# A change to a kernel

A Trainium2 kernel in Tile for eight cores. Each change is traced through the code before it is run; then its result is given, and at the end why.

## The inputs

From the reference program:

~~~python
D_MODEL = 1024
BATCH = 1
SEQ = 256
DEPTH = 2
PLE_DIM = 256
D_FF = 2752
M_HEADS = 4
M_HEAD_DIM = 256
M_WIDTH = M_HEADS * M_HEAD_DIM
M_CHUNK = 64
CONV_K = 4
A_Q_HEADS = 16
A_KV_HEADS = 4
A_HEAD_DIM = 64
A_GROUP = A_Q_HEADS // A_KV_HEADS
A_WIDTH = A_Q_HEADS * A_HEAD_DIM
A_KV_WIDTH = A_KV_HEADS * A_HEAD_DIM
WINDOW = 128
A_BLOCK = 128
EPS = 1e-6
N_IN = 4 * M_WIDTH + 2 * M_HEADS + A_WIDTH + 2 * A_KV_WIDTH + 2 * D_MODEL
kernel_name = "hybrid_mlstm_swa_macaron_ple"
_drawn_inputs = setup_float32
def setup_float32(seed: int = 0) -> dict:
    key = jax.random.key(0)
    ks = jax.random.split(key, 32)
    def w(k, fan_in, fan_out, scale=1.0):
        return jax.random.normal(k, (DEPTH, fan_in, fan_out), jnp.float32) * (scale * fan_in ** -0.5)
    def gain(k, n):
        return 1.0 + 0.05 * jax.random.normal(k, (DEPTH, n), jnp.float32)
    f_bias = jnp.linspace(3.0, 6.0, M_HEADS, dtype=jnp.float32)[None, :] + 0.1 * jax.random.normal(ks[10], (DEPTH, M_HEADS), jnp.float32)
    return {
        "x": jax.random.normal(ks[0], (BATCH, SEQ, D_MODEL), jnp.float32),
        "p": jax.random.normal(ks[1], (DEPTH, BATCH, SEQ, PLE_DIM), jnp.float32),
        "ffn1_norm": gain(ks[2], D_MODEL),
        "ffn1_w_gate": w(ks[3], D_MODEL, D_FF),
        "ffn1_w_up": w(ks[4], D_MODEL, D_FF),
        "ffn1_w_down": w(ks[5], D_FF, D_MODEL, 0.5),
        "mix_norm": gain(ks[6], D_MODEL),
        "w_in": w(ks[7], D_MODEL, N_IN),
        "m_conv_w": jax.random.normal(ks[8], (DEPTH, CONV_K, 2 * M_WIDTH), jnp.float32) * (CONV_K ** -0.5),
        "m_conv_b": 0.02 * jax.random.normal(ks[9], (DEPTH, 2 * M_WIDTH), jnp.float32),
        "m_igate_b": 0.1 * jax.random.normal(ks[11], (DEPTH, M_HEADS), jnp.float32),
        "m_fgate_b": f_bias,
        "m_out_norm": gain(ks[12], M_WIDTH),
        "a_q_norm": gain(ks[13], A_HEAD_DIM),
        "a_k_norm": gain(ks[14], A_HEAD_DIM),
        "a_sinks": 0.5 * jax.random.normal(ks[15], (DEPTH, A_Q_HEADS), jnp.float32),
        "w_branch_m": w(ks[16], M_WIDTH, D_MODEL),
        "w_branch_a": w(ks[17], A_WIDTH, D_MODEL),
        "w_out": w(ks[18], D_MODEL, D_MODEL, 0.5),
        "ffn2_norm": gain(ks[19], D_MODEL),
        "ffn2_w_gate": w(ks[20], D_MODEL, D_FF),
        "ffn2_w_up": w(ks[21], D_MODEL, D_FF),
        "ffn2_w_down": w(ks[22], D_FF, D_MODEL, 0.5),
        "ple_norm": gain(ks[23], D_MODEL),
        "ple_gate_w": w(ks[24], D_MODEL, D_MODEL),
        "ple_proj_w": w(ks[25], PLE_DIM, D_MODEL, 0.5),
    }
def setup_float32(seed=0):
    import zlib
    import numpy as np
    out = dict(_drawn_inputs(seed))
    spreads = {}
    factors = {'ffn1_norm': 3.786,
     'mix_norm': 3.174,
     'm_conv_b': 46.192,
     'm_igate_b': 200.0,
     'm_out_norm': 5.676,
     'a_q_norm': 8.0,
     'a_k_norm': 8.0,
     'a_sinks': 56.852,
     'ffn2_norm': 4.157,
     'ple_norm': 37.663}
    for name, (base, spread) in spreads.items():
        noise = np.random.default_rng([zlib.crc32(name.encode()), seed]).standard_normal(out[name].shape)
        drawn = base * np.exp(spread * noise) if base else spread * noise
        out[name] = __import__('jax').numpy.asarray(drawn.astype(out[name].dtype))
    for name, factor in factors.items():
        out[name] = (out[name] * factor).astype(out[name].dtype)
    return out
def setup_inputs():
    return {k: jnp.asarray(v).astype(jnp.bfloat16) for k, v in setup_float32(0).items()}
~~~

## The kernel

This version passes the check below. Parts that the changes do not touch are left out, as marked.

~~~python
import math
import concourse.bass as bass
from concourse import mybir
BF = mybir.dt.bfloat16
HF = mybir.dt.float16
F32 = mybir.dt.float32
AF = mybir.ActivationFunctionType
ALU = mybir.AluOpType
AX = mybir.AxisListType
GROUP = [list(range(8))]
ALL = ("core_a", "core_b", "hbm")
PAIR = ("core_a", "core_b")
P = 128
T = 256
KC = 8
EPS = 1e-6
HALF = (slice(0, 128), slice(128, 256))
def input_shard_spec():
    return {
        "ffn1_w_gate": (None, None, ALL),
        "ffn1_w_up": (None, None, ALL),
        "ffn1_w_down": (None, ALL, None),
# ... lines 23 to 37 left out
    }
def kernel(tc, ins, outs):
    nc = tc.nc
    pid = nc.sync.partition_id()
    head = nc.sync.snap(pid // 2)
# ... lines 43 to 50 left out
class Kernel:
    def __init__(self, tc, nc, ins, outs, pid, head, cp, wp, xp, kp, pp):
        self.tc, self.nc, self.ins, self.outs = tc, nc, ins, outs
        self.pid, self.head = pid, head
        self.cp, self.wp, self.xp, self.kp, self.pp = cp, wp, xp, kp, pp
    def const(self, name, shape, dt):
        return self.cp.tile(shape, dt, name=name, tag=name)
    def work(self, name, shape, dt, bufs=2):
        if name in ("it", "ft", "ab", "lf", "nm"):
            return self.kp.tile(shape, dt, name=name, tag="rowf", bufs=3)
        if name in ("am", "d2", "hm", "ma", "mm", "tp", "pls", "t1", "gz"):
            return self.kp.tile(shape, dt, name=name, tag="f32", bufs=4)
        if name in ("hb", "ho"):
            return self.kp.tile(shape, dt, name=name, tag={"hb": "hg", "ho": "sq"}[name], bufs=2)
        if name in ("aqk", "ar", "tg", "asq", "qn", "act", "hmb", "ha", "mg", "e2"):
            bufs = 1
        return self.kp.tile(shape, dt, name=name, tag=name, bufs=bufs)
    def psA(self, name, dt=F32, shape=None):
        return self.pp.tile(shape or [P, 512], dt, name=name, tag="A", bufs=4)
    def psB(self, name, dt=F32, shape=None):
        return self.pp.tile(shape or [P, 512], dt, name=name, tag="B", bufs=3)
    def psS(self, name, dt=F32, shape=None):
        return self.pp.tile(shape or [P, 512], dt, name=name, tag="S", bufs=1)
    def run(self):
        nc, tc = self.nc, self.tc
        self.h = self.const("hres", [P, T], F32)
        self.last = None
        self.load_x()
        self.plan()
        self.need("f1", 0)
        self.need("mixif", 0)
        self.need("mixaqk", 0)
        self.small_params()
        self.consts()
        self.pend = []
        self.sem_i = self.hi = self.ai = 0
        self.shared = {}
        with tc.collective(replica_groups=GROUP, shared_outs=self.exchange_tiles(), sems=54) as cc:
            self.cc = cc
            eng = mybir.EngineType
            guard = tc.manual_schedule(engines={eng.PE, eng.Activation, eng.DVE, eng.Pool})
# ... lines 92 to 99 left out
            guard.__exit__(None, None, None)
    def table(self, name):
        self.nc.scalar.preload_act_table_set({"silu": "silu_and_others", "ln": "natural_log_exp_and_others"}[name])
    def mm(self, *a, **k):
        self.last = self.nc.tensor.matmul(*a, **k)
        return self.last
    def warm(self, n):
        if n <= 0:
            return
        pw = self.psS("wm")
        for _ in range(n):
            self.nc.tensor.matmul(pw[:], self.wz[:, 0:P], self.wz[:], start=True, stop=True)
    def emit(self, gate):
        key, cost, fn = self.queue.pop(0)
        d = fn()
        if gate is not None:
            self.tc.add_manual_dep(d.ins, gate.ins.name, mybir.DependencyInfo(mybir.DependencyClass.Sync, mybir.DependencyReason.DATA), reason="weight load pacing")
        return cost
    def pump(self, us):
        self.credit = min(self.credit + us, 2.0)
        while self.queue and self.credit > 0.5 * self.queue[0][1]:
            self.credit -= self.emit(self.last)
    def need(self, nm, L):
        while any(q[0] == (nm, L) for q in self.queue):
            self.emit(self.last)
        return self.W[{"mix": "mix", "pps": "ple"}.get(nm[:3], nm), L]
    def plan(self):
        nc, ins = self.nc, self.ins
        pid, head = self.pid, self.head
        self.W, self.queue, self.credit = {}, [], 0.0
        W = self.W
        def lazy(key, name, shape, bufs=2):
            def get():
                d = W.setdefault(key, {})
                if name not in d:
                    d[name] = self.wtile(name, shape, bufs)
                return d[name]
            return get
        def add(key, cost, out, src):
            self.queue.append((key, cost, lambda: nc.sync.dma_start(out=out(), in_=src())))
        def ffn(L, nm, key):
            key = (key, L)
            wg, wu, wd = lazy(key, "wg", [P, KC, 344]), lazy(key, "wu", [P, KC, 344]), lazy(key, "wd", [P, 3, 1024])
# ... lines 143 to 149 left out
        def mix(L):
            key = ("mix", L)
            win = ins["w_in"]
            def sub(n):
                return ("mix" + n, L)
            def sl(s, t, c0, off, n, cost, ks=(0, 8)):
                add(sub(s), cost, lambda: t()[:, ks[0] : ks[1], c0 : c0 + n], lambda: win[L, :, bass.ds(off, n)].rearrange("(k p) f -> p k f", p=P)[:, ks[0] : ks[1], :])
            t = lazy(key, "wifr", [P, KC, 8])
            add(sub("if"), 0.45, lambda: t()[:], lambda: win[L, :, 4096:4104].rearrange("(k p) f -> p k f", p=P))
            aqk = lazy(key, "waqk", [P, KC, 256])
            sl("aqk", aqk, 0, pid * P + 4104, P, 1.4)
            sl("aqk", aqk, 128, head * 64 + 5128, 64, 0.8)
            v = lazy(key, "wv", [P, KC, 320])
            sl("v", v, 0, pid * P + 2048, P, 1.4)
            sl("v", v, 128, head * 512 + 2176 - pid * P, P, 1.4)
            sl("v", v, 256, head * 64 + 5384, 64, 0.8)
            qk = lazy(key, "wqk", [P, KC, 512])
            for o in range(2):
                for k in (0, 4):
                    sl("qk", qk, o * 256, head * 256 + o * 1024, 256, 0.73, (k, k + 4))
            g = lazy(key, "wgt", [P, KC, 384])
            sl("g", g, 0, pid * P + 3072, P, 1.4)
            b = lazy(key, "wb", [P, 3, KC, P])
            sl("g", g, 256, pid * P + 6664, P, 1.4)
            add(sub("b"), 1.4, lambda: b()[:, 1], lambda: ins["w_branch_a"][L].rearrange("(k p) f -> p k f", p=P))
            sl("g", g, 128, pid * P + 5640, P, 1.4)
            add(sub("b"), 1.4, lambda: b()[:, 0], lambda: ins["w_branch_m"][L].rearrange("(k p) f -> p k f", p=P))
            add(sub("b"), 1.4, lambda: b()[:, 2], lambda: ins["w_out"][L].rearrange("(k p) f -> p k f", p=P))
        def ple(L):
            key = ("ple", L)
            wg, wp, pn = lazy(key, "wpg", [P, KC, P]), lazy(key, "wpp", [P, 2, P]), lazy(key, "pn", [P, 2, T])
            kp = ("pps", L)
            add(kp, 0.4, lambda: pn()[:], lambda: ins["p"][L, 0].rearrange("(a p) f -> p a f", p=P))
            add(kp, 0.4, lambda: wp()[:], lambda: ins["ple_proj_w"][L].rearrange("(k p) f -> p k f", p=P))
            return lambda: add(key, 1.4, lambda: wg()[:], lambda: ins["ple_gate_w"][L].rearrange("(k p) f -> p k f", p=P))
        for L in range(2):
# ... lines 186 to 189 left out
            rest()
    def share(self, L, name, shape, dt, init=None, bufs=1):
        key = (L, name)
        if key not in self.shared:
            t = self.work(name, shape, dt, bufs=bufs)
            if init is not None:
                init(t)
            self.shared[key] = t
        return self.shared[key]
    def consts(self):
        nc = self.nc
        self.identf = self.const("identf", [P, P], F32)
# ... lines 202 to 211 left out
        self.inv_d = self.const("inv_d", [8, 1], BF)
# ... lines 213 to 217 left out
        self.nhalf = self.const("nhalf", [P, 2], F32)
        nc.vector.memset(self.nhalf[:], -0.5)
        self.epsc = self.const("epsc", [P, 1], F32)
        nc.vector.memset(self.epsc[:], EPS)
        self.inv8 = self.const("inv8", [8, P], BF)
# ... lines 223 to 229 left out
        self.onerow = self.const("onerow", [1, T], F32)
# ... lines 231 to 244 left out
    def exchange_tiles(self):
        xp = self.xp
        n = 3
        self.hT = [xp.tile([P, KC, T], HF, name=f"hT{i}", tag=f"hT{i}") for i in range(n)]
        self.st = [xp.tile([8, T], BF, name=f"st{i}", tag=f"st{i}") for i in range(n)]
        self.a2a = [xp.tile([P, KC, T], HF, name=f"a2a{i}", tag=f"a2a{i}") for i in range(2)]
        self.hmG = xp.tile([P, KC, T], HF, name="hmG", tag="hmG")
        self.haG = xp.tile([P, KC, T], HF, name="haG", tag="haG")
        self.mgG = xp.tile([P, KC, T], HF, name="mgG", tag="mgG")
        self.outG = xp.tile([P, 2, KC, P], BF, name="outG", tag="outG")
        return [t[:] for t in [*self.hT, *self.st, *self.a2a, self.hmG, self.haG, self.mgG, self.outG]]
    def sem(self):
        s = self.cc.sems[self.sem_i]
        self.sem_i += 1
        return s
    def gather(self, dst, src, pat="R p f -> S p R f", **kw):
        s = self.sem()
        kw = kw or {"repeat": pat}
        inc = self.cc.remote_dma_broadcast_einops(dst, src, remote_sem=s, **kw)
        self.cc.wait_inc(s, inc, acquire=[dst])
    def load_x(self):
        nc = self.nc
        x = self.ins["x"]
        self.xa = self.kp.tile([P, 2, 1024], BF, name="xa", tag="dn", bufs=1)
        for a in range(2):
            nc.sync.dma_start(out=self.xa[:, a, :], in_=x[0, a * P : (a + 1) * P, :])
        self.xo = self.const("xo", [P, 2, P], BF)
        self.prow = self.const("prow", [10, P], BF)
        self.frow = self.const("frow", [8, P], BF)
        ins = self.ins
        nc.scalar.dma_start(out=self.frow[:], in_=ins["ffn1_norm"][0].rearrange("(k p) -> k p", p=P))
        self.crow = self.const("crow", [10, 512], BF)
    def small_params(self):
        nc, ins = self.nc, self.ins
        nc.sync.dma_start(out=self.prow[0:2, :], in_=ins["ffn1_norm"][:, bass.ds(self.pid * P, P)])
        nc.sync.dma_start(out=self.xo[:], in_=ins["x"][0, :, bass.ds(self.pid * P, P)].rearrange("(a p) f -> p a f", p=P))
        for o in range(2):
            nc.sync.dma_start(out=self.crow[0:8, o * 256 : (o + 1) * 256], in_=ins["m_conv_w"][:, :, bass.ds(self.head * 256 + o * 1024, 256)].rearrange("l j c -> (l j) c"))
            nc.sync.dma_start(out=self.crow[8:10, o * 256 : (o + 1) * 256], in_=ins["m_conv_b"][:, bass.ds(self.head * 256 + o * 1024, 256)])
    def first_input(self):
        nc = self.nc
        xT = self.xT = self.hT[2]
        self.warm(7)
        self.gf = self.const("gf", [P, 8], F32)
        pw = self.psS("pgf", BF, [P, 8])
        nc.tensor.transpose(pw[:], self.frow[:], self.ident[0:8, 0:8])
        nc.vector.tensor_copy(self.gf[:], pw[:])
        self.xms = self.const("xms", [P, 2], F32)
        self.table("silu")
        junk = self.kp.tile([P, 1024], BF, name="junk", tag="sc", bufs=2)
        for a in range(2):
            nc.scalar.activation(junk[:], self.xa[:, a, :], AF.Square, scale=1.0 / 32, accum_out=self.xms[:, a : a + 1])
        self.param_loads()
        for half in range(2):
            pt = self.psA("xtp", BF, [P, 4, T])
            for a in range(2):
                for k in range(4):
                    kk = half * 4 + k
                    nc.tensor.transpose(pt[:, k, a * P : (a + 1) * P], self.xa[:, a, kk * P : (kk + 1) * P], self.ident[:])
            for k in range(4):
                kk = half * 4 + k
                nc.vector.tensor_scalar(xT[:, kk, :], pt[:, k, :], self.gf[:, kk : kk + 1], None, ALU.mult)
    def param_loads(self):
        nc, ins = self.nc, self.ins
# ... lines 309 to 318 left out
    def param_transposes(self):
        nc = self.nc
        nc.scalar.activation(self.arow[:, 64:128], self.arow[:, 0:64], AF.Copy)
        pw = self.psB("pgp", BF, [P, 16])
        nc.tensor.transpose(pw[:, 0:10], self.prow[:], self.ident[0:10, 0:10])
        nc.tensor.transpose(pw[:, 10:14], self.arow[:], self.ident[0:4, 0:4])
        pc = self.psB("pcw", BF, [P, 4, 16])
        for i in range(4):
            nc.tensor.transpose(pc[:, i, 0:10], self.crow[:, i * P : (i + 1) * P], self.ident[0:10, 0:10])
        pt = self.psB("pt", BF, [P, T])
        for a in range(2):
            nc.tensor.transpose(pt[:, a * P : (a + 1) * P], self.xo[:, a, :], self.ident[:])
        return pw, pc, pt
    def conv_params(self, pw, pc, pt):
        nc = self.nc
        self.gp = self.const("gp", [P, 10], F32)
        nc.vector.tensor_copy(self.gp[:], pw[:, 0:10])
        nc.vector.tensor_copy(self.h[:], pt[:])
        self.ga = self.const("ga", [P, 4], F32)
        nc.vector.tensor_copy(self.ga[:], pw[:, 10:14])
        self.cwp = self.const("cwp", [P, 4, 10], F32)
        nc.vector.tensor_copy(self.cwp[:], pc[:, :, 0:10])
        self.gph = self.const("gph", [P, 8], F32)
        nc.vector.tensor_scalar(self.gph[:], self.gp[:, 0:8], 0.5, None, ALU.mult)
        self.g_mo = self.const("g_mo", [P, 2], F32)
        nc.vector.tensor_scalar(self.g_mo[:], self.gp[:, 8:10], 0.5, None, ALU.mult)
        self.g_aqm = self.const("g_aqm", [P, 2, 2], F32)
        nc.vector.memset(self.g_aqm[:], 0.0)
        for e in range(2):
            es = slice(e * 64, (e + 1) * 64)
            nc.vector.tensor_copy(self.g_aqm[es, :, e], self.ga[es, 0:2])
        self.g_ak = self.ga[:, 2:4]
        self.sink = self.const("sink", [P, 4], F32)
        nc.vector.tensor_copy(self.sink[:], self.sinkb[:])
        self.sink8 = self.const("sink8", [P, 4], F32)
        nc.vector.tensor_scalar(self.sink8[:], self.sink[:], 8.0, None, ALU.mult)
        self.gb = self.const("gb", [1, 4], F32)
        nc.vector.tensor_copy(self.gb[:], self.gbb[:])
    def conv_diag(self, L):
        nc = self.nc
        dg = self.wp.tile([P, 4, 4, P], BF, name="dg", tag="dg", bufs=1)
        for i in range(4):
            for j in range(4):
                nc.vector.tensor_scalar(dg[:, i, j, :], self.ident[:], self.cwp[:, i, 4 * L + j : 4 * L + j + 1], None, ALU.mult)
        return dg
    def wtile(self, name, shape, bufs):
        return self.wp.tile(shape, BF, name=name, tag=name, bufs=bufs)
    def pre_h(self, gi):
        if gi is None:
            return None
        hgp = self.work("hgp", [P, T], F32, bufs=1)
        self.nc.vector.tensor_scalar(hgp[:], self.h[:], self.gp[:, gi : gi + 1], None, ALU.mult)
        return hgp
# ... lines 372 to 387 left out
        ps = self.psS("pst", F32, [1, P])
# ... lines 389 to 392 left out
    def defer(self, x, sq):
        self.pend.append((x, sq))
    def flush(self):
        for x, sq in self.pend:
            self.send_st(x, sq)
        self.pend = []
    def recv(self):
        i = (self.hi - 1) % 3
        return self.hT[i], self.st[i]
    def rstd_col(self, x, st):
        nc = self.nc
        rcol = self.work("rcol", [P, 1], F32, bufs=4)
        vc = self.work("vc", [P, 1], F32)
# ... lines 406 to 412 left out
        return rcol
    def rstd_row(self, x, rcol, R):
        pr = self.psS("pr", F32, [P, P])
        self.mm(pr[:], rcol[:].to_broadcast([P, P]), self.identf[:], start=True, stop=True)
        self.nc.scalar.activation(R[:, HALF[x]], pr[:], AF.Copy)
    def ffn(self, L, nm, gnext):
# ... lines 419 to 425 left out
        a2a = self.a2a[self.ai % 2]
        self.ai += 1
        act = self.work("act", [P, 3, T], HF)
        R = self.work("R", [P, T], F32, 1)
        def pgu(x, m, pg, slot, u):
            mw = 128 if m < 2 else 88
            wt = (wg, wu)[u]
            for k in range(KC):
                self.mm(pg[0:mw, slot, u, :], wt[:, k, m * P : m * P + mw], hT[:, k, HALF[x]], start=(k == 0), stop=(k == 7))
                if k == 0 and u == 0 and (x == 0 or (nm, L) != ("f1", 0)):
                    self.pump(0.0 if x + m == 0 else 1.6)
        def evict(x, m0, n, mw, pg):
            ts = HALF[x]
            rb = R[0:mw, ts][:, None, :].to_broadcast([mw, n, P])
            t1 = self.work("t1", [P, 2, P], F32)
            nc.vector.tensor_tensor(t1[0:mw, 0:n, :], pg[0:mw, 0:n, 0, :], rb, ALU.mult)
            sg = self.work("sg", [P, 2, P], HF)
            nc.scalar.activation(sg[0:mw, 0:n, :], t1[0:mw, 0:n, :], AF.Silu)
            t2 = self.work("t2", [P, 2, P], HF)
            nc.vector.tensor_tensor(t2[0:mw, 0:n, :], pg[0:mw, 0:n, 1, :], rb, ALU.mult)
            nc.vector.tensor_tensor(act[0:mw, m0 : m0 + n, ts], sg[0:mw, 0:n, :], t2[0:mw, 0:n, :], ALU.mult)
        for x in range(2):
# ... lines 448 to 455 left out
            evict(x, 0, 2, P, pg)
            pg = self.psB("pgu", F32, [P, 2, 2, P])
            pgu(x, 2, pg, 0, 0)
            pgu(x, 2, pg, 0, 1)
            evict(x, 2, 1, 88, pg)
        dn = self.work("dn", [P, 2, KC, P], HF, 1)
        for x in range(2):
            ts = HALF[x]
            pd = [self.psA(f"pd{i}", F32, [P, 4, P]) for i in range(2)]
            for m in range(3):
                mw = 128 if m < 2 else 88
                for c in range(KC):
                    self.mm(pd[c // 4][:, c % 4, :], wd[0:mw, m, c * P : (c + 1) * P], act[0:mw, m, ts], start=(m == 0 and c % 4 == 0), stop=(m == 2), skip_group_check=True)
            nc.vector.tensor_copy(dn[:, x, 0:4, :], pd[0][:])
# ... lines 470 to 474 left out
                else:
                    self.conv_params(*tr)
        hgp = self.pre_h(gnext)
        if nm == "f1":
            self.table("ln")
            self.prep_mix(L)
        self.warm(2)
        self.hop("po", lambda x, k: (self.ident[:], a2a[:, k, HALF[x]]), hgp, gnext)
    def hop(self, name, operands, hgp, gnext):
        sq = None
        for x in range(2):
            po = self.psB(name, F32, [P, P])
            for k in range(KC):
                lhs, rhs = operands(x, k)
                self.mm(po[:], lhs, rhs, start=(k == 0), stop=(k == 7))
            sq = self.send_h(x, po[:], hgp, gnext)
            if x == 0:
                self.warm(3)
                self.send_st(0, sq)
        self.defer(1, sq)
    def prep_mix(self, L):
        nc = self.nc
        self.need("mixif", L)
        w = self.need("mixaqk", L)
        w["if"] = self.wtile("wif", [P, KC, 33], 2)
        head = nc.gpsimd.snap(nc.gpsimd.partition_id() // 2)
        nc.gpsimd.memset(w["if"][:], 0.0)
        for i in range(2):
            nc.gpsimd.tensor_copy(w["if"][:, :, 32 * i : 32 * i + 1], w["wifr"][:, :, bass.ds(head + 4 * i, 1)])
        nc.gpsimd.tensor_copy(w["waqk"][:, :, 192:256], w["waqk"][:, :, 128:192])
    def mix(self, L, gnext):
        nc = self.nc
        hT, st = self.recv()
        w = self.need("mixaqk", L)
        Ls = slice(L, L + 1)
        W = lambda n, s, d, b=2: self.work(n, s, d, bufs=b)
        z = W("z", [P, 4, T + 3], HF, 1)
        nc.vector.memset(z[:, :, 0:3], 0.0)
        qk = W("qkT", [P, 4, T], HF, 1)
        v = W("vv", [P, 2, 320], HF, 1)
        kn = W("kn", [P, T], HF, 1)
        rB = W("rB", [1, T], F32, 1)
        rC = W("rC", [1, T], F32, 1)
        rG = W("rG", [1, T], F32, 1)
        cc = W("ccol", [P, 2], F32, 1)
        dg = self.conv_diag(L)
        hgp = self.pre_h(gnext)
        paq = self.psB("paq", F32, [P, 2, T])
        for x in range(2):
            for i in range(2):
                for k in range(KC):
                    self.mm(paq[:, i, HALF[x]], w["waqk"][:, k, i * P : (i + 1) * P], hT[:, k, HALF[x]], start=(k == 0), stop=(k == 7))
                    if k == 0:
                        self.pump(0.8)
                self.flush()
        asq = W("asq", [P, 2, T], BF)
        nc.scalar.activation(asq[:], paq[:], AF.Square)
        pR = self.psS("pR", F32, [P, T])
        self.mm(pR[:], self.inv8[:], st[:], start=True, stop=True)
        R = W("R", [P, T], F32, 1)
        nc.scalar.activation(R[:], pR[:], AF.Ln, bias=self.epsc[:])
        nc.scalar.activation(R[:], R[:], AF.Exp, scale=-0.5)
        pif = self.psB("pif", F32, [33, T])
        for k in range(KC):
            self.mm(pif[:], w["if"][:, k, :], hT[:, k, :], start=(k == 0), stop=(k == 7))
            if k == 0:
                self.pump(1.0)
        ift = W("ift", [33, T], F32, 1)
        nc.vector.tensor_tensor(ift[:], pif[:], R[0:33], ALU.mult)
        ft = W("ft", [1, T], F32)
        nc.vector.tensor_scalar(ft[:], ift[32:33, :], self.gb[:, 2 + L : 3 + L], None, ALU.add)
        pss = self.psA("pss", F32, [P, 2, T])
        for i in range(2):
            self.mm(pss[:, i, :], self.eps8[:], st[:], start=(i == 0), stop=False, skip_group_check=True)
        for i in range(2):
            self.mm(pss[:, i, :], self.blk[:], asq[:, i, :], start=False, stop=True, skip_group_check=True)
        pcol = self.psS("pcol", F32, [P, 2])
        for a in range(2):
            self.mm(pcol[:, a : a + 1], st[:, HALF[a]], self.inv_d[:], start=True, stop=True)
        ar = W("ar", [P, 2, T], F32)
        nc.scalar.activation(ar[:], pss[:], AF.Ln, bias=self.eps2[:])
        nc.scalar.activation(ar[:], ar[:], AF.Exp, scale=-0.5)
        ab = W("ab", [1, T], F32)
        nc.vector.scalar_tensor_tensor(ab[:], ft[:], -1.0, ft[:], ALU.mult, ALU.max)
        nc.scalar.activation(ab[:], ab[:], AF.Exp, scale=-1.0)
        nc.scalar.activation(ab[:], ab[:], AF.Ln, bias=1.0)
        rcol = W("rcol2", [P, 2], F32)
        nc.scalar.activation(rcol[:], pcol[:], AF.Ln, bias=self.epsc[:])
        nc.scalar.activation(rcol[:], rcol[:], AF.Exp, scale=-0.5)
        qn = W("qn", [P, 2, T], HF)
        nc.vector.scalar_tensor_tensor(kn[:], paq[:, 1, :], self.g_ak[:, Ls], ar[:, 1, :], ALU.mult, ALU.mult)
        for e in range(2):
            nc.vector.scalar_tensor_tensor(qn[:, e, :], paq[:, 0, :], self.g_aqm[:, L, e : e + 1], ar[:, 0, :], ALU.mult, ALU.mult)
        lf = W("lf", [1, T], F32)
        nc.vector.scalar_tensor_tensor(lf[:], ft[:], 0.0, ab[:], ALU.min, ALU.subtract)
        nc.vector.tensor_tensor_scan(rB[:], self.onerow[:], lf[:], 0.0, ALU.mult, ALU.add)
        self.need("mixv", L)
        for a in range(2):
            pv = self.psB("pv", F32, [P, 320])
            for k in range(KC):
                self.mm(pv[:], hT[:, k, HALF[a]], w["wv"][:, k, :], start=(k == 0), stop=(k == 7))
                if k == 0:
                    self.pump(2.0)
# ... lines 578 to 589 left out
        def soft(a):
            nk = a + 1
            psc = pscs[a]
            mx = W("mx", [P, 2], F32)
            nc.vector.tensor_reduce(mx[:], psc[:], AX.X, ALU.max)
            cols = slice(2 * L, 2 * L + 2)
            nc.vector.tensor_tensor(mx[:], mx[:], self.sink8[:, cols], ALU.max)
            nmx = W("nmx", [P, 2], F32)
            nc.vector.tensor_scalar(nmx[:], mx[:], -0.125, None, ALU.mult)
            es_ = W("es_", [P, 2], F32)
            nc.vector.tensor_tensor(es_[:], self.sink[:, cols], nmx[:], ALU.add)
            pe = W("pe", [P, 2, nk * P], F32)
            rs = W("rs", [P, 2], F32)
            for e in range(2):
                nc.scalar.activation(pe[:, e, :], psc[:, e, :], AF.Exp, bias=nmx[:, e : e + 1], scale=0.125, accum_out=rs[:, e : e + 1])
            nc.scalar.activation(es_[:], es_[:], AF.Exp)
            scs[a] = (nk, pe, rs, es_)
        pTs = {}
        def probs(a):
            nk, pe, rs, es_ = scs[a]
            nc.vector.tensor_tensor(rs[:], rs[:], es_[:], ALU.add)
            nc.vector.reciprocal(rs[:], rs[:])
            pb = W("pb", [P, 2, nk * P], HF)
            for e in range(2):
                nc.vector.tensor_scalar(pb[:, e, :], pe[:, e, :], rs[:, e : e + 1], None, ALU.mult)
            ptp = self.psS("ptp", HF, [P, 2, 2, P])
            for e in range(2):
                for n in range(nk):
                    nc.tensor.transpose(ptp[:, e, n, :], pb[:, e, n * P : (n + 1) * P], self.identh[:])
            pT = W("pT", [P, 2, 2, P], HF)
            nc.vector.tensor_copy(pT[:, :, 0:nk, :], ptp[:, :, 0:nk, :])
            pTs[a] = (nk, pT)
        pzs = {}
        def qmm(i):
            pz = pzs[i] = self.psB("pz", F32, [P, T])
            for k in range(KC):
                self.mm(pz[:], w["wqk"][:, k, i * P : (i + 1) * P], hT[:, k, :], start=(k == 0), stop=(k == 7))
                if k == 0:
                    self.pump(1.5)
        def zev(i):
            nc.vector.tensor_tensor(z[:, i, 3 : 3 + T], pzs[i][:], R[:], ALU.mult)
        gz = W("gz3", [P, 3, T], HF, 1)
        tg = W("tg", [P, 3, T], HF)
        def gmm(i):
            pg = self.psB("pg3", F32, [P, T])
            for k in range(KC):
                self.mm(pg[:], w["wgt"][:, k, i * P : (i + 1) * P], hT[:, k, :], start=(k == 0), stop=(k == 7))
                if k == 0 and i == 0:
                    self.pump(1.0)
            nc.vector.tensor_tensor(gz[:, i, :], pg[:], R[:], ALU.mult)
        self.need("mixqk", L)
        qmm(0)
        nc.vector.scalar_tensor_tensor(rC[:], ift[0:1, :], self.gb[:, Ls], rB[:], ALU.add, ALU.subtract)
        nc.vector.tensor_tensor_scan(rG[:], self.onerow[:], rC[:], 0.0, ALU.mult, ALU.max)
        soft(0)
        zev(0)
        soft(1)
        qmm(1)
        pG = self.psA("pG", F32, [P, 3, P])
        for i, a in enumerate((0, 1, 1)):
            self.mm(pG[:, i, :], self.mone[:], rG[:, HALF[a]], start=(i == 0), stop=(i == 1), skip_group_check=True)
        for i in (0, 2):
            self.mm(pG[:, i, :], self.ident[:], self.maskT[:], start=False, stop=True, skip_group_check=True)
        pc = self.psS("pc", F32, [P, 2])
        for a in range(2):
            self.mm(pc[:, a : a + 1], rC[:, HALF[a]], self.onerow[:, 0:1], start=True, stop=True)
        nc.vector.tensor_copy(cc[:], pc[:])
        am = W("am3", [P, 3, P], F32, 1)
        zev(1)
        nm = W("nm", [1, T], F32)
        nc.gpsimd.tensor_tensor(nm[:], rB[:], rG[:], ALU.add)
        nc.vector.tensor_scalar(nm[:], nm[:], -28.0, None, ALU.max)
        for i, a in enumerate((0, 0, 1)):
            nc.scalar.activation(am[:, i, :], pG[:, i, :], AF.Exp, bias=cc[:, a : a + 1])
        e2 = W("e2", [1, T], BF)
        nc.scalar.activation(e2[:], nm[:], AF.Exp, scale=-2.0, bias=self.lneps[:])
        self.table("silu")
        qmm(2)
        self.need("mixg", L)
        gmm(0)
        qmm(3)
        probs(0)
        zev(2)
        zev(3)
        for i in range(4):
            pcv = self.psB("pcv", F32, [P, T])
            for j in range(4):
                self.mm(pcv[:], dg[:, i, j, :], z[:, i, j : j + T], start=(j == 0), stop=(j == 3))
            self.pump(1.0)
            nc.scalar.activation(qk[:, i, :], pcv[:], AF.Silu, bias=self.cb(L, i))
        probs(1)
        Pms, hms, sqns, d2s = [], [], [], []
        for x in range(2):
            pS = self.psB("pS", F32, [P, 2, P])
            for j in range(x + 1):
                for d in range(2):
                    self.mm(pS[:, j, :], qk[:, 2 + d, HALF[j]], qk[:, d, HALF[x]], start=(d == 0), stop=(d == 1))
            Pm = W("Pm", [P, 2, P], HF)
            nc.vector.scalar_tensor_tensor(Pm[:, 0 : x + 1, :], pS[:, 0 : x + 1, :], 0.0625, am[:, x : 2 * x + 1, :], ALU.mult, ALU.mult)
            Pms.append(Pm)
        pha = self.psS("pha", F32, [P, T])
        for a in range(2):
            nk, pT = pTs[a]
            for e in range(2):
                for n in range(nk):
                    self.mm(pha[e * 64 : (e + 1) * 64, HALF[a]], v[:, n, 256:320], pT[:, e, n, :], start=(n == 0), stop=(n == nk - 1))
        ha = W("ha", [P, T], HF)
        nc.vector.tensor_copy(ha[:], pha[:])
        self.gather(self.haG[:], ha[:])
        nc.scalar.activation(tg[:, 0, :], gz[:, 0, :], AF.Tanh, scale=0.5)
        self.table("ln")
        nc.vector.tensor_scalar(tg[:, 0, :], tg[:, 0, :], 1.0, None, ALU.add)
        for x in range(2):
            Pm = Pms[x]
            pn = self.psA("pn", F32, [P, 3, P])
            for i in range(3):
                for j in range(x + 1):
# ... lines 707 to 718 left out
        for x in range(2):
# ... lines 720 to 726 left out
            nc.scalar.activation(d2[:], d2[:], AF.Ln)
            nc.scalar.activation(d2[:], d2[:], AF.Exp, scale=-0.5)
        for x in range(2):
            self.hm_out(x, hmb, hms[x], d2s[x])
        self.table("silu")
        gmm(2)
        gmm(1)
        nc.scalar.activation(tg[:, 1:3, :], gz[:, 1:3, :], AF.Tanh, scale=0.5)
        self.need("mixb", L)
        pa = self.psB("pa", F32, [P, T])
        for k in range(KC):
            self.mm(pa[:], w["wb"][:, 1, k, :], self.haG[:, k, :], start=(k == 0), stop=(k == 7))
# ... lines 739 to 753 left out
    def hm_out(self, x, hmb, hm1, d2):
        self.nc.vector.tensor_tensor(hmb[:, x, :], hm1[:], d2[:], ALU.mult)
        self.gather(self.hmG[:, :, HALF[x]], hmb[:, x, :])
    def cb(self, L, i):
        return self.cwp[:, i, 8 + L : 9 + L]
    def ple_proj(self, L):
        nc = self.nc
        w = self.need("pps", L)
        wp, pn = w["wpp"], w["pn"]
        pT = self.kp.tile([P, 2, T], BF, name="plT", tag="asq", bufs=1)
# ... lines 764 to 771 left out
        pls = self.pls = self.kp.tile([P, T], HF, name="plsb", tag="plsb", bufs=1)
        nc.vector.tensor_copy(pls[:], pl[:])
    def ple(self, L, gnext):
# ... lines 775 to 777 left out
        hT, st = self.recv()
        R = self.work("R", [P, T], F32, 1)
# ... lines 780 to 815 left out
~~~

## The check

Each version is built for the chip and then run in the instruction-level simulator with its race detector on. The run must end, and the outputs must be finite and agree with the reference within bounds. A version can fail by a data race, a semaphore race, a deadlock, NaN or inf, wrong values, a read of memory that it has not written, or a refusal by the build. The simulator fills memory that was never written with NaN and refuses most reads of bytes that still belong to an earlier tile. Tile gives a tile its slot at its first write; tiles of one tag take their slots in the order in which the code first writes them, while other ready work may be reordered; a deadlock over slots is found when the kernel is built.

## Change 1, to the kernel above

~~~diff
--- before.py
+++ after.py
@@ -75,6 +75,7 @@
         nc, tc = self.nc, self.tc
         self.h = self.const("hres", [P, T], F32)
         self.last = None
+        self.base = nc.tensor.snap(nc.tensor.partition_id() // 2 * 2)
         self.load_x()
         self.plan()
         self.need("f1", 0)
@@ -85,7 +86,7 @@
         self.pend = []
         self.sem_i = self.hi = self.ai = 0
         self.shared = {}
-        with tc.collective(replica_groups=GROUP, shared_outs=self.exchange_tiles(), sems=54) as cc:
+        with tc.collective(replica_groups=GROUP, shared_outs=self.exchange_tiles(), sems=56) as cc:
             self.cc = cc
             eng = mybir.EngineType
             guard = tc.manual_schedule(engines={eng.PE, eng.Activation, eng.DVE, eng.Pool})
@@ -159,16 +160,15 @@
             aqk = lazy(key, "waqk", [P, KC, 256])
             sl("aqk", aqk, 0, pid * P + 4104, P, 1.4)
             sl("aqk", aqk, 128, head * 64 + 5128, 64, 0.8)
+            qk = lazy(key, "wqk", [P, KC, 256])
+            for o in range(2):
+                sl("qk", qk, o * P, pid * P + o * 1024, P, 1.4)
+            g = lazy(key, "wgt", [P, KC, 384])
+            sl("o", g, 0, pid * P + 3072, P, 1.4)
             v = lazy(key, "wv", [P, KC, 320])
             sl("v", v, 0, pid * P + 2048, P, 1.4)
             sl("v", v, 128, head * 512 + 2176 - pid * P, P, 1.4)
             sl("v", v, 256, head * 64 + 5384, 64, 0.8)
-            qk = lazy(key, "wqk", [P, KC, 512])
-            for o in range(2):
-                for k in (0, 4):
-                    sl("qk", qk, o * 256, head * 256 + o * 1024, 256, 0.73, (k, k + 4))
-            g = lazy(key, "wgt", [P, KC, 384])
-            sl("g", g, 0, pid * P + 3072, P, 1.4)
             b = lazy(key, "wb", [P, 3, KC, P])
             sl("g", g, 256, pid * P + 6664, P, 1.4)
             add(sub("b"), 1.4, lambda: b()[:, 1], lambda: ins["w_branch_a"][L].rearrange("(k p) f -> p k f", p=P))
@@ -251,8 +251,9 @@
         self.hmG = xp.tile([P, KC, T], HF, name="hmG", tag="hmG")
         self.haG = xp.tile([P, KC, T], HF, name="haG", tag="haG")
         self.mgG = xp.tile([P, KC, T], HF, name="mgG", tag="mgG")
+        self.qkG = xp.tile([P, 8, 2, T], HF, name="qkG", tag="qkG")
         self.outG = xp.tile([P, 2, KC, P], BF, name="outG", tag="outG")
-        return [t[:] for t in [*self.hT, *self.st, *self.a2a, self.hmG, self.haG, self.mgG, self.outG]]
+        return [t[:] for t in [*self.hT, *self.st, *self.a2a, self.hmG, self.haG, self.mgG, self.qkG, self.outG]]
     def sem(self):
         s = self.cc.sems[self.sem_i]
         self.sem_i += 1
@@ -273,14 +274,14 @@
         self.frow = self.const("frow", [8, P], BF)
         ins = self.ins
         nc.scalar.dma_start(out=self.frow[:], in_=ins["ffn1_norm"][0].rearrange("(k p) -> k p", p=P))
-        self.crow = self.const("crow", [10, 512], BF)
+        self.crow = self.const("crow", [10, 2 * P], BF)
     def small_params(self):
         nc, ins = self.nc, self.ins
         nc.sync.dma_start(out=self.prow[0:2, :], in_=ins["ffn1_norm"][:, bass.ds(self.pid * P, P)])
         nc.sync.dma_start(out=self.xo[:], in_=ins["x"][0, :, bass.ds(self.pid * P, P)].rearrange("(a p) f -> p a f", p=P))
         for o in range(2):
-            nc.sync.dma_start(out=self.crow[0:8, o * 256 : (o + 1) * 256], in_=ins["m_conv_w"][:, :, bass.ds(self.head * 256 + o * 1024, 256)].rearrange("l j c -> (l j) c"))
-            nc.sync.dma_start(out=self.crow[8:10, o * 256 : (o + 1) * 256], in_=ins["m_conv_b"][:, bass.ds(self.head * 256 + o * 1024, 256)])
+            nc.sync.dma_start(out=self.crow[0:8, o * P : (o + 1) * P], in_=ins["m_conv_w"][:, :, bass.ds(self.pid * P + o * 1024, P)].rearrange("l j c -> (l j) c"))
+            nc.sync.dma_start(out=self.crow[8:10, o * P : (o + 1) * P], in_=ins["m_conv_b"][:, bass.ds(self.pid * P + o * 1024, P)])
     def first_input(self):
         nc = self.nc
         xT = self.xT = self.hT[2]
@@ -322,8 +323,8 @@
         pw = self.psB("pgp", BF, [P, 16])
         nc.tensor.transpose(pw[:, 0:10], self.prow[:], self.ident[0:10, 0:10])
         nc.tensor.transpose(pw[:, 10:14], self.arow[:], self.ident[0:4, 0:4])
-        pc = self.psB("pcw", BF, [P, 4, 16])
-        for i in range(4):
+        pc = self.psB("pcw", BF, [P, 2, 16])
+        for i in range(2):
             nc.tensor.transpose(pc[:, i, 0:10], self.crow[:, i * P : (i + 1) * P], self.ident[0:10, 0:10])
         pt = self.psB("pt", BF, [P, T])
         for a in range(2):
@@ -336,17 +337,12 @@
         nc.vector.tensor_copy(self.h[:], pt[:])
         self.ga = self.const("ga", [P, 4], F32)
         nc.vector.tensor_copy(self.ga[:], pw[:, 10:14])
-        self.cwp = self.const("cwp", [P, 4, 10], F32)
+        self.cwp = self.const("cwp", [P, 2, 10], F32)
         nc.vector.tensor_copy(self.cwp[:], pc[:, :, 0:10])
         self.gph = self.const("gph", [P, 8], F32)
         nc.vector.tensor_scalar(self.gph[:], self.gp[:, 0:8], 0.5, None, ALU.mult)
         self.g_mo = self.const("g_mo", [P, 2], F32)
         nc.vector.tensor_scalar(self.g_mo[:], self.gp[:, 8:10], 0.5, None, ALU.mult)
-        self.g_aqm = self.const("g_aqm", [P, 2, 2], F32)
-        nc.vector.memset(self.g_aqm[:], 0.0)
-        for e in range(2):
-            es = slice(e * 64, (e + 1) * 64)
-            nc.vector.tensor_copy(self.g_aqm[es, :, e], self.ga[es, 0:2])
         self.g_ak = self.ga[:, 2:4]
         self.sink = self.const("sink", [P, 4], F32)
         nc.vector.tensor_copy(self.sink[:], self.sinkb[:])
@@ -356,8 +352,8 @@
         nc.vector.tensor_copy(self.gb[:], self.gbb[:])
     def conv_diag(self, L):
         nc = self.nc
-        dg = self.wp.tile([P, 4, 4, P], BF, name="dg", tag="dg", bufs=1)
-        for i in range(4):
+        dg = self.wp.tile([P, 2, 4, P], BF, name="dg", tag="dg", bufs=1)
+        for i in range(2):
             for j in range(4):
                 nc.vector.tensor_scalar(dg[:, i, j, :], self.ident[:], self.cwp[:, i, 4 * L + j : 4 * L + j + 1], None, ALU.mult)
         return dg
@@ -459,6 +455,8 @@
             pgu(x, 2, pg, 0, 1)
             evict(x, 2, 1, 88, pg)
         dn = self.work("dn", [P, 2, KC, P], HF, 1)
+        if nm == "f1":
+            self.prep_mix(L)
         for x in range(2):
             ts = HALF[x]
             pd = [self.psA(f"pd{i}", F32, [P, 4, P]) for i in range(2)]
@@ -475,9 +473,6 @@
                 else:
                     self.conv_params(*tr)
         hgp = self.pre_h(gnext)
-        if nm == "f1":
-            self.table("ln")
-            self.prep_mix(L)
         self.warm(2)
         self.hop("po", lambda x, k: (self.ident[:], a2a[:, k, HALF[x]]), hgp, gnext)
     def hop(self, name, operands, hgp, gnext):
@@ -496,78 +491,103 @@
         nc = self.nc
         self.need("mixif", L)
         w = self.need("mixaqk", L)
-        w["if"] = self.wtile("wif", [P, KC, 33], 2)
         head = nc.gpsimd.snap(nc.gpsimd.partition_id() // 2)
-        nc.gpsimd.memset(w["if"][:], 0.0)
+        nc.gpsimd.memset(w["waqk"][:, :, 192:256], 0.0)
         for i in range(2):
-            nc.gpsimd.tensor_copy(w["if"][:, :, 32 * i : 32 * i + 1], w["wifr"][:, :, bass.ds(head + 4 * i, 1)])
-        nc.gpsimd.tensor_copy(w["waqk"][:, :, 192:256], w["waqk"][:, :, 128:192])
+            nc.gpsimd.tensor_copy(w["waqk"][:, :, 192 + 32 * i : 193 + 32 * i], w["wifr"][:, :, bass.ds(head + 4 * i, 1)])
     def mix(self, L, gnext):
         nc = self.nc
         hT, st = self.recv()
         w = self.need("mixaqk", L)
         Ls = slice(L, L + 1)
         W = lambda n, s, d, b=2: self.work(n, s, d, bufs=b)
-        z = W("z", [P, 4, T + 3], HF, 1)
+        z = W("z", [P, 2, T + 3], HF, 1)
         nc.vector.memset(z[:, :, 0:3], 0.0)
-        qk = W("qkT", [P, 4, T], HF, 1)
+        qk = W("qkT", [P, 2, T], HF, 1)
         v = W("vv", [P, 2, 320], HF, 1)
-        kn = W("kn", [P, T], HF, 1)
+        kn = W("kn", [64, T], HF, 1)
         rB = W("rB", [1, T], F32, 1)
         rC = W("rC", [1, T], F32, 1)
         rG = W("rG", [1, T], F32, 1)
         cc = W("ccol", [P, 2], F32, 1)
         dg = self.conv_diag(L)
         hgp = self.pre_h(gnext)
-        paq = self.psB("paq", F32, [P, 2, T])
+        gz = W("gz3", [P, 3, T], HF, 1)
+        tg = W("tg", [P, 3, T], HF)
+        def proj(ps, wt, c0):
+            for k in range(KC):
+                self.mm(ps, wt[:, k, c0 : c0 + P], hT[:, k, :], start=(k == 0), stop=(k == 7))
+        def gmm(i):
+            pg = self.psB("pg3", F32, [P, T])
+            proj(pg[:], w["wgt"], i * P)
+            nc.vector.tensor_tensor(gz[:, i, :], pg[:], R[:], ALU.mult)
+        self.need("mixqk", L)
+        pzs = [self.psB("pz", F32, [P, T]) for i in range(2)]
         for x in range(2):
             for i in range(2):
                 for k in range(KC):
-                    self.mm(paq[:, i, HALF[x]], w["waqk"][:, k, i * P : (i + 1) * P], hT[:, k, HALF[x]], start=(k == 0), stop=(k == 7))
-                    if k == 0:
-                        self.pump(0.8)
+                    self.mm(pzs[i][:, HALF[x]], w["wqk"][:, k, i * P : (i + 1) * P], hT[:, k, HALF[x]], start=(k == 0), stop=(k == 7))
                 self.flush()
-        asq = W("asq", [P, 2, T], BF)
-        nc.scalar.activation(asq[:], paq[:], AF.Square)
-        pR = self.psS("pR", F32, [P, T])
-        self.mm(pR[:], self.inv8[:], st[:], start=True, stop=True)
+        self.need("mixo", L)
+        pcol = self.psS("pcol", F32, [P, 2])
+        for a in range(2):
+            self.mm(pcol[:, a : a + 1], st[:, HALF[a]], self.inv_d[:], start=True, stop=True)
+        vc = W("vc2", [P, 2], F32)
+        nc.vector.tensor_scalar(vc[:], pcol[:], EPS, None, ALU.add)
+        rcol = W("rcol2", [P, 2], F32)
+        nc.gpsimd.tensor_tensor(rcol[:], vc[:], self.nhalf[:], ALU.pow)
         R = W("R", [P, T], F32, 1)
-        nc.scalar.activation(R[:], pR[:], AF.Ln, bias=self.epsc[:])
-        nc.scalar.activation(R[:], R[:], AF.Exp, scale=-0.5)
-        pif = self.psB("pif", F32, [33, T])
-        for k in range(KC):
-            self.mm(pif[:], w["if"][:, k, :], hT[:, k, :], start=(k == 0), stop=(k == 7))
-            if k == 0:
-                self.pump(1.0)
+        pg0 = self.psB("pg3", F32, [P, T])
+        proj(pg0[:], w["wgt"], 0)
+        pr = self.psS("pr", F32, [P, T])
+        for a in range(2):
+            self.mm(pr[:, HALF[a]], rcol[:, a : a + 1].to_broadcast([P, P]), self.identf[:], start=True, stop=True)
+        nc.scalar.activation(R[:], pr[:], AF.Copy)
+        for i in range(2):
+            nc.vector.tensor_tensor(z[:, i, 3 : 3 + T], pzs[i][:], R[:], ALU.mult)
+        nc.vector.tensor_tensor(gz[:, 0, :], pg0[:], R[:], ALU.mult)
+        paq = [self.psA("paq", F32, [P, T]) for i in range(2)]
+        proj(paq[1][:], w["waqk"], P)
+        self.pump(1.0)
         ift = W("ift", [33, T], F32, 1)
-        nc.vector.tensor_tensor(ift[:], pif[:], R[0:33], ALU.mult)
+        nc.vector.tensor_tensor(ift[:], paq[1][64:97, :], R[64:97], ALU.mult)
         ft = W("ft", [1, T], F32)
         nc.vector.tensor_scalar(ft[:], ift[32:33, :], self.gb[:, 2 + L : 3 + L], None, ALU.add)
+        ab = W("ab", [1, T], F32)
+        nc.vector.scalar_tensor_tensor(ab[:], ft[:], -1.0, ft[:], ALU.mult, ALU.max)
+        for i in range(2):
+            pcv = self.psB("pcv", F32, [P, T])
+            for j in range(4):
+                self.mm(pcv[:], dg[:, i, j, :], z[:, i, j : j + T], start=(j == 0), stop=(j == 3))
+            nc.scalar.activation(qk[:, i, :], pcv[:], AF.Silu, bias=self.cb(L, i))
+        nc.scalar.activation(tg[:, 0, :], gz[:, 0, :], AF.Tanh, scale=0.5)
+        self.table("ln")
+        self.gather(self.qkG[:].rearrange("p r i t -> p r (i t)"), qk[:].rearrange("p i t -> p (i t)"))
+        nc.scalar.activation(ab[:], ab[:], AF.Exp, scale=-1.0)
+        nc.scalar.activation(ab[:], ab[:], AF.Ln, bias=1.0)
+        proj(paq[0][:], w["waqk"], 0)
+        asq = W("asq", [P, 2, T], BF)
+        for i in range(2):
+            nc.scalar.activation(asq[:, i, :], paq[i][:], AF.Square)
         pss = self.psA("pss", F32, [P, 2, T])
         for i in range(2):
             self.mm(pss[:, i, :], self.eps8[:], st[:], start=(i == 0), stop=False, skip_group_check=True)
         for i in range(2):
             self.mm(pss[:, i, :], self.blk[:], asq[:, i, :], start=False, stop=True, skip_group_check=True)
-        pcol = self.psS("pcol", F32, [P, 2])
-        for a in range(2):
-            self.mm(pcol[:, a : a + 1], st[:, HALF[a]], self.inv_d[:], start=True, stop=True)
         ar = W("ar", [P, 2, T], F32)
         nc.scalar.activation(ar[:], pss[:], AF.Ln, bias=self.eps2[:])
         nc.scalar.activation(ar[:], ar[:], AF.Exp, scale=-0.5)
-        ab = W("ab", [1, T], F32)
-        nc.vector.scalar_tensor_tensor(ab[:], ft[:], -1.0, ft[:], ALU.mult, ALU.max)
-        nc.scalar.activation(ab[:], ab[:], AF.Exp, scale=-1.0)
-        nc.scalar.activation(ab[:], ab[:], AF.Ln, bias=1.0)
-        rcol = W("rcol2", [P, 2], F32)
-        nc.scalar.activation(rcol[:], pcol[:], AF.Ln, bias=self.epsc[:])
-        nc.scalar.activation(rcol[:], rcol[:], AF.Exp, scale=-0.5)
-        qn = W("qn", [P, 2, T], HF)
-        nc.vector.scalar_tensor_tensor(kn[:], paq[:, 1, :], self.g_ak[:, Ls], ar[:, 1, :], ALU.mult, ALU.mult)
-        for e in range(2):
-            nc.vector.scalar_tensor_tensor(qn[:, e, :], paq[:, 0, :], self.g_aqm[:, L, e : e + 1], ar[:, 0, :], ALU.mult, ALU.mult)
+        nc.vector.tensor_scalar(tg[:, 0, :], tg[:, 0, :], 1.0, None, ALU.add)
         lf = W("lf", [1, T], F32)
         nc.vector.scalar_tensor_tensor(lf[:], ft[:], 0.0, ab[:], ALU.min, ALU.subtract)
         nc.vector.tensor_tensor_scan(rB[:], self.onerow[:], lf[:], 0.0, ALU.mult, ALU.add)
+        nc.vector.scalar_tensor_tensor(rC[:], ift[0:1, :], self.gb[:, Ls], rB[:], ALU.add, ALU.subtract)
+        nc.vector.tensor_tensor_scan(rG[:], self.onerow[:], rC[:], 0.0, ALU.mult, ALU.max)
+        qn = W("qn", [64, 2, T], HF)
+        nc.vector.scalar_tensor_tensor(kn[:], paq[1][0:64, :], self.ga[0:64, 2 + L : 3 + L], ar[0:64, 1, :], ALU.mult, ALU.mult)
+        for e in range(2):
+            es = slice(e * 64, (e + 1) * 64)
+            nc.vector.scalar_tensor_tensor(qn[:, e, :], paq[0][es, :], self.ga[es, L : L + 1], ar[es, 0, :], ALU.mult, ALU.mult)
         self.need("mixv", L)
         for a in range(2):
             pv = self.psB("pv", F32, [P, 320])
@@ -619,32 +639,8 @@
             pT = W("pT", [P, 2, 2, P], HF)
             nc.vector.tensor_copy(pT[:, :, 0:nk, :], ptp[:, :, 0:nk, :])
             pTs[a] = (nk, pT)
-        pzs = {}
-        def qmm(i):
-            pz = pzs[i] = self.psB("pz", F32, [P, T])
-            for k in range(KC):
-                self.mm(pz[:], w["wqk"][:, k, i * P : (i + 1) * P], hT[:, k, :], start=(k == 0), stop=(k == 7))
-                if k == 0:
-                    self.pump(1.5)
-        def zev(i):
-            nc.vector.tensor_tensor(z[:, i, 3 : 3 + T], pzs[i][:], R[:], ALU.mult)
-        gz = W("gz3", [P, 3, T], HF, 1)
-        tg = W("tg", [P, 3, T], HF)
-        def gmm(i):
-            pg = self.psB("pg3", F32, [P, T])
-            for k in range(KC):
-                self.mm(pg[:], w["wgt"][:, k, i * P : (i + 1) * P], hT[:, k, :], start=(k == 0), stop=(k == 7))
-                if k == 0 and i == 0:
-                    self.pump(1.0)
-            nc.vector.tensor_tensor(gz[:, i, :], pg[:], R[:], ALU.mult)
-        self.need("mixqk", L)
-        qmm(0)
-        nc.vector.scalar_tensor_tensor(rC[:], ift[0:1, :], self.gb[:, Ls], rB[:], ALU.add, ALU.subtract)
-        nc.vector.tensor_tensor_scan(rG[:], self.onerow[:], rC[:], 0.0, ALU.mult, ALU.max)
         soft(0)
-        zev(0)
         soft(1)
-        qmm(1)
         pG = self.psA("pG", F32, [P, 3, P])
         for i, a in enumerate((0, 1, 1)):
             self.mm(pG[:, i, :], self.mone[:], rG[:, HALF[a]], start=(i == 0), stop=(i == 1), skip_group_check=True)
@@ -655,7 +651,6 @@
             self.mm(pc[:, a : a + 1], rC[:, HALF[a]], self.onerow[:, 0:1], start=True, stop=True)
         nc.vector.tensor_copy(cc[:], pc[:])
         am = W("am3", [P, 3, P], F32, 1)
-        zev(1)
         nm = W("nm", [1, T], F32)
         nc.gpsimd.tensor_tensor(nm[:], rB[:], rG[:], ALU.add)
         nc.vector.tensor_scalar(nm[:], nm[:], -28.0, None, ALU.max)
@@ -663,27 +658,15 @@
             nc.scalar.activation(am[:, i, :], pG[:, i, :], AF.Exp, bias=cc[:, a : a + 1])
         e2 = W("e2", [1, T], BF)
         nc.scalar.activation(e2[:], nm[:], AF.Exp, scale=-2.0, bias=self.lneps[:])
-        self.table("silu")
-        qmm(2)
-        self.need("mixg", L)
-        gmm(0)
-        qmm(3)
         probs(0)
-        zev(2)
-        zev(3)
-        for i in range(4):
-            pcv = self.psB("pcv", F32, [P, T])
-            for j in range(4):
-                self.mm(pcv[:], dg[:, i, j, :], z[:, i, j : j + T], start=(j == 0), stop=(j == 3))
-            self.pump(1.0)
-            nc.scalar.activation(qk[:, i, :], pcv[:], AF.Silu, bias=self.cb(L, i))
         probs(1)
         Pms, hms, sqns, d2s = [], [], [], []
         for x in range(2):
             pS = self.psB("pS", F32, [P, 2, P])
             for j in range(x + 1):
                 for d in range(2):
-                    self.mm(pS[:, j, :], qk[:, 2 + d, HALF[j]], qk[:, d, HALF[x]], start=(d == 0), stop=(d == 1))
+                    s = bass.ds(self.base + d, 1)
+                    self.mm(pS[:, j, :], self.qkG[:, s, 1, HALF[j]].squeeze(1), self.qkG[:, s, 0, HALF[x]].squeeze(1), start=(d == 0), stop=(d == 1))
             Pm = W("Pm", [P, 2, P], HF)
             nc.vector.scalar_tensor_tensor(Pm[:, 0 : x + 1, :], pS[:, 0 : x + 1, :], 0.0625, am[:, x : 2 * x + 1, :], ALU.mult, ALU.mult)
             Pms.append(Pm)
@@ -696,9 +679,6 @@
         ha = W("ha", [P, T], HF)
         nc.vector.tensor_copy(ha[:], pha[:])
         self.gather(self.haG[:], ha[:])
-        nc.scalar.activation(tg[:, 0, :], gz[:, 0, :], AF.Tanh, scale=0.5)
-        self.table("ln")
-        nc.vector.tensor_scalar(tg[:, 0, :], tg[:, 0, :], 1.0, None, ALU.add)
         for x in range(2):
             Pm = Pms[x]
             pn = self.psA("pn", F32, [P, 3, P])
~~~

### Trace

1. Hunks in order.
   - `run`: `self.base`, a PE register value; `sems` 54 to 56.
   - `plan`: `wqk` becomes 256 columns and is queued after `waqk`; `wgt` columns 0:128 get key `mixo`; columns 256:384 and 128:256 keep `mixg`.
   - `exchange_tiles`: `qkG` [P,8,2,T] HF.
   - `crow`, `cwp`, `dg` and the transposes go from four blocks to two; `g_aqm` goes.
   - `ffn`: `prep_mix` moves before the down projection; `table("ln")` goes.
   - `prep_mix`: gate columns enter `waqk` at 192 and 224; `wif` goes.
   - `mix`, first part: `pz` pair, `rcol2` by pow, `pr`, `paq` pair in tag A, conv, and a gather into `qkG`.
   - `mix`, later: `qmm`, `zev`, the old `gmm`, several `pump` calls and `need("mixg", L)` are removed; `pS` reads `qkG`.

2. Head mapping. Core `pid` convolves q and k channels `pid * P` to `pid * P + 127`. Head h owns channels 256h to 256h+255, which are cores 2h and 2h+1. `partition_id() // 2 * 2` gives 2h, and `bass.ds(self.base + d, 1)` selects the two halves. Index 0 is q and 1 is k; `qkG[:, s, 1, HALF[j]]` replaces `qk[:, 2 + d, ...]`. The mapping agrees. The gather views source and destination as [P,512] and [P,8,512], matching `"R p f -> S p R f"`. Each layer takes one more semaphore: two layers, 54 + 2 = 56.

3. Can a fast core's layer 1 overwrite `qkG` while a peer reads layer 0? The peer's `pS` matmuls precede its `pha` matmuls on PE, and `ha` is sent only after `pha` is read. The Trainium skill's TensorE page says matmuls complete in program order. Other cores wait for that `haG` gather before going on, so `self.gather(self.haG[:], ha[:])` closes this.

4. Gates. `memset(w["waqk"][:, :, 192:256], 0.0)`, then copies to 192 and 224, so in `paq[1]` the input gate lands on partition 64 and the forget gate on 96. `paq[1][64:97]` with `R[64:97]` gives 33 rows; `ift[0:1]` and `ift[32:33]` hold the two gates. One input is PSUM and one SBUF. The values agree.

5. Attention rows. Formerly q was masked over 128 partitions against a duplicated k. Now `qn[:, e]` takes rows `es` of `paq[0]`, with `ga` and `ar` both starting at partition 64 for e=1, into rows 0:64; `kn` takes rows 0:64. The score matmul is in left-out lines, but whole-tile operands of 64 rows give the same sum. `blk` is left out; the old separate q heads require it to separate the 64-row blocks.

6. PSUM slots. B holds `pz`, `pz`, `pg3`: three of three. `pcv` needs a `pz` slot, freed by the DVE write of `z`, which needs R, which needs `pr` in S. PE reaches `pr` before `pcv`, and `pcol` in S is freed by `vc`. No circle. A holds `paq[1]`, `paq[0]`, `pss`; slots come at first write, so the reversed order is harmless. The `pz` halves open one group at a time per bank, each finished before the next `start`.

7. Activation tables. The silu set serves Silu and Tanh, then `self.table("ln")` serves Ln and Exp until `hm_out`, after which `table("silu")` returns. R uses only Copy. Consistent.

8. Space. `qkG` adds 8 × 2 × 256 × 2 = 8192 bytes. `wqk` saves 8 × 256 × 2 × 2 = 8192, `dg` another 4096; `wif`, `z` and `qkT` shrink. Total falls.

9. Who loads `wgt` columns 128:384 before `gmm(2)` and `gmm(1)`? Formerly `self.need("mixg", L)` emitted every `mixg` entry before the first gate matmul. It is deleted; `need("mixo", L)` covers only columns 0:128. Loads are queued lambdas, so the write exists only once `emit` runs. The queue after `aqk` is: qk0, qk1, o, v0, v1, v2, g256, branch_a (`mixb`), g128, branch_m, w_out. Only pumps can emit the `mixg` entries before `need("mixb", L)`, which stands after both `gmm` calls.

10. Layer 0 by hand, starting at credit 0. `need` does not charge credit. In `f1`, only x=0 pumps: 0.0 at m=0; at m=1, 1.6 > 0.7 emits qk0, leaving 0.2; at m=2, 1.8 emits qk1, leaving 0.4. In `mix`, `need("mixqk")` finds nothing and `need("mixo")` emits o. `pump(1.0)` gives 1.4 and emits v0, leaving 0.0. `need("mixv")` emits v1 and v2. `pv`, a=0: `pump(2.0)` gives 2.0, emits g256, leaving 0.6, not above 0.7. `pv`, a=1: capped at 2.0, emits branch_a, leaving 0.6. g128 is next and stays queued. The pumps of `qmm`, the old `gmm` and `pcv` are gone, and the printed lines from there to `gmm(1)` hold none.

11. Consequence. `gmm(2)` reads columns 256:384, loaded. `gmm(1)` reads `w["wgt"]` columns 128:256, whose DMA is emitted only by the following `need("mixb", L)`. In program order the read has no earlier writer, so no dependency makes it wait; the later DMA is instead ordered after the read. The layer's slot is fresh, and these bytes have never been written.

12. What could overturn this? Left-out parts of `ffn`, `plan` and `mix` (the stretch after `pv`, the stretches around `pn`) might hold another `pump`; after the last `pv` pump, 0.1 more credit would emit g128. The printed lines show none, so a doubt remains but no closing line.

13. Remaining places. `rcol2` is written on Pool from `vc2` and `nhalf`, all SBUF, so no PSUM operand reaches GpSimd. The moved `prep_mix` waits on loads gated by an already issued matmul, so no circle arises.

14. Weighing. Indexing, slots, tables and exchange ordering close. The removed `need("mixg", L)` leaves layer 0's `gmm(1)` reading unwritten weight columns on the printed pump budget, independent of schedule. The forecast is a read of never-written memory, met first in that matmul; NaN would only follow from it.

Verdict before the run: it reads memory that it has not written, or goes out of bounds (chance of passing: 30 in 100).

### Result

The version read memory that it had not written, or went out of bounds.

~~~text
concourse.bass_interp.WorkerFailure: Worker process crashed during simulation: 1 (exit code 1), 4 (exit code 1), 5 (exit code 1), 6 (exit code 1), 8 (exit code 1)
Worker 1 raised RuntimeError: Attempt to read data for sbuf tensor wgt_613 (id: 101) accessed memory that's uninitialized
(The other workers' errors are in this exception's `raised`, and on stderr.)
~~~

## Trying a fix

Steps 9 to 11 found this fault. The message's `wgt_613` (id 101) on worker 1 is the `wgt` tile that they trace; `gmm(1)` reads columns 128:256 before their load is emitted. Its five workers fit a shared emission order; steps 9 to 11 give no worker numbers.

~~~diff
--- before.py
+++ after.py
@@ -659,4 +659,5 @@
         e2 = W("e2", [1, T], BF)
         nc.scalar.activation(e2[:], nm[:], AF.Exp, scale=-2.0, bias=self.lneps[:])
+        self.need("mixg", L)
         probs(0)
         probs(1)
~~~

`self.need("mixg", L)` emits the queue up to the last `mixg` load, so both gate slices have a writer in program order before `gmm(2)` and `gmm(1)`. The gating matmul is already issued and no tile or semaphore is added, so no new circle or space is expected. What remains is a hidden fault in the new `qkG` exchange, in the 64-row score operands in left-out lines, or in values; the failed run never compared them. Passing is likely. Chance of passing: 82 in 100.

The patched version passed the check.

The pass confirms that forcing every `mixg` load before the gate matmuls suffices, and that the new `qkG` exchange and 64-row operands raised no later fault in the check; the patched version was not run on a chip. The patch cures the fault and keeps the change. It gives up only credit pacing of the `mixg` loads still queued there and of `w_branch_a` where that load is still queued; by step 10's count, only the load of columns 128:256 is left to force in layer 0. The message does not name `gmm(1)`, which rests on step 10's count and left-out lines.

## Why change 1 failed

The deciding rule comes from the code and the message: a read of a tile must follow its write in traced order, and `sl` only queues a lambda whose DMA exists once `emit` runs. Before the change, `self.need("mixg", L)` protected these columns whatever the pump credit. A chip would be harmed too, since nothing makes the matmul wait for the later DMA and it would multiply whatever those bytes held before the load (not run).

The trace in hindsight. Steps 9 to 11 decided it: the removed `need`, the queue order and the credit count all recount.

Step 8 is false where it says "`dg` another 4096". The tile goes from 4 × 4 × 128 × 2 = 4096 bytes to 2 × 4 × 128 × 2 = 2048, so it saves 2048; the total still falls. Step 13 is too broad where it says that `prep_mix` waits on loads gated by an already issued matmul: in layer 0 `run` emits them while `self.last` is None, so they have no gate. That adds no circle.

Step 5 rested on the left-out `blk` and score matmul. Step 10 rested on the left-out queue assembly in `plan` and parts of `ffn`. The result fits the answer that step 12 leaned to: no unseen pump loaded the slice in time, if `gmm(1)` is the reader. The patched version keeps the exchange, gate and slot changes of steps 2 to 7.

To carry over. When a change splits a lazily queued weight load into several keys or removes a `need`, check that each column slice's load is emitted before its first read, either by a `need` that reaches it or, where none is left, by pump credit counted by hand.
